# A change to a kernel

A Trainium2 kernel in Tile. Each change is traced through the code before it is run; then its result is given, and at the end why.

## The inputs

From the reference program:

~~~python
D_MODEL = 1024
BATCH = 1
SEQ = 512
DEPTH = 1
D_CONV = 1024
CONV_K = 31
D_RNN = 1280
LRU_HEADS = 16
LRU_BLOCK = D_RNN // LRU_HEADS
LRU_CONV_K = 4
LRU_C = 8.0
D_FF = ((int(math.ceil(8 * D_MODEL / 3)) + 255) // 256) * 256
IN_SPLITS = (2 * D_CONV, D_RNN, D_RNN, D_MODEL, D_MODEL)
D_IN = sum(IN_SPLITS)
EPS = 1e-6
kernel_name = "hybrid_conformer_conv_rglru_gated_block"
_drawn_inputs = setup_inputs
def setup_inputs(seed: int = 0) -> dict:
    key = jax.random.key(seed)
    ks = jax.random.split(key, 32)
    f32 = jnp.float32
    L = DEPTH
    def nrm(k, shape, fan_in, scale=1.0):
        return jax.random.normal(k, shape, f32) * (scale * fan_in ** -0.5)
    def small(k, shape, s=0.02):
        return jax.random.normal(k, shape, f32) * s
    x = jax.random.normal(ks[0], (BATCH, SEQ, D_MODEL), f32)
    a0 = jax.random.uniform(ks[16], (L, D_RNN), f32, 0.9, 0.999)
    lru_lambda = jnp.log(a0) - jnp.log1p(-a0)
    return {
        "x": x,
        "norm1_g": 1.0 + small(ks[1], (L, D_MODEL)),
        "w_in": nrm(ks[2], (L, D_MODEL, D_IN), D_MODEL),
        "b_in": small(ks[3], (L, D_IN)),
        "conv_dw_w": nrm(ks[4], (L, CONV_K, D_CONV), CONV_K),
        "conv_dw_b": small(ks[5], (L, D_CONV)),
        "conv_ln_g": 1.0 + small(ks[6], (L, D_CONV)),
        "conv_ln_b": small(ks[7], (L, D_CONV)),
        "conv_w_out": nrm(ks[8], (L, D_CONV, D_MODEL), D_CONV),
        "conv_b_out": small(ks[9], (L, D_MODEL)),
        "lru_conv_w": nrm(ks[10], (L, LRU_CONV_K, D_RNN), LRU_CONV_K),
        "lru_conv_b": small(ks[11], (L, D_RNN)),
        "lru_wa": nrm(ks[12], (L, LRU_HEADS, LRU_BLOCK, LRU_BLOCK), LRU_BLOCK),
        "lru_ba": small(ks[13], (L, D_RNN)),
        "lru_wx": nrm(ks[14], (L, LRU_HEADS, LRU_BLOCK, LRU_BLOCK), LRU_BLOCK),
        "lru_bx": small(ks[15], (L, D_RNN)),
        "lru_lambda": lru_lambda,
        "lru_w_out": nrm(ks[17], (L, D_RNN, D_MODEL), D_RNN),
        "w_mix_out": nrm(ks[18], (L, D_MODEL, D_MODEL), D_MODEL),
        "norm2_g": 1.0 + small(ks[19], (L, D_MODEL)),
        "ffn_w1": nrm(ks[20], (L, D_MODEL, D_FF), D_MODEL),
        "ffn_w3": nrm(ks[21], (L, D_MODEL, D_FF), D_MODEL),
        "ffn_w2": nrm(ks[22], (L, D_FF, D_MODEL), D_FF),
        "norm_f_g": 1.0 + small(ks[23], (D_MODEL,)),
    }
def setup_inputs(seed=0):
    import zlib
    import numpy as np
    out = dict(_drawn_inputs(seed))
    spreads = {}
    factors = {'norm1_g': 5.179,
     'b_in': 2.971,
     'conv_dw_b': 16.362,
     'conv_ln_g': 40.078,
     'conv_ln_b': 42.212,
     'conv_b_out': 30.379,
     'lru_conv_b': 11.073,
     'lru_ba': 41.321,
     'lru_bx': 35.742,
     'norm2_g': 16.303,
     'norm_f_g': 24.489}
    for name, (base, spread) in spreads.items():
        noise = np.random.default_rng([zlib.crc32(name.encode()), seed]).standard_normal(out[name].shape)
        drawn = base * np.exp(spread * noise) if base else spread * noise
        out[name] = __import__('jax').numpy.asarray(drawn.astype(out[name].dtype))
    for name, factor in factors.items():
        out[name] = (out[name] * factor).astype(out[name].dtype)
    return out
~~~

## The kernel

This version passes the check below. Parts that the changes do not touch are left out, as marked.

~~~python
from contextlib import ExitStack, nullcontext
import concourse.bass as bass
import concourse.tile as tile
from concourse import bass_isa, mybir
from concourse.masks import make_identity
from concourse._compat import with_exitstack
F32 = mybir.dt.float32
F32R = mybir.dt.float32r
AF = mybir.ActivationFunctionType
ALU = mybir.AluOpType
P = 128
T = 512
D = 1024
# ... lines 14 to 17 left out
KL = 4
# ... lines 19 to 21 left out
NT = T // P
ND = D // P
NR = DR // P
NF = DF // P
SLOTS, SHORT = 61, 5
RAW = 8
HL = 5
AHEAD = 4
WARM, WARM_LATER = 13, 5
PACK = HB // 2
ROWS_G = HB + PACK
MEAN_LAG, LAG = 12, 9
LANE_IN, LANE_OUT, XB_LAG, STEP_ROOM, LOAD_AHEAD, GATE_LAG = 3, 0, 1, 8.3, 2, 2
PIECES = 3
SEVEN = (1, 2, 3, 4, 5, 6, 7, 8, 9, 10)
BEGUN, BEGUN_LATER = (1, 2), (3,)
STORED = BEGUN + BEGUN_LATER
OUT_SUMS_OF = 2
# ... lines 40 to 46 stand in the diff
    ("norm1_g", 8), ("b_in", 52), ("conv_dw_b", 8), ("conv_ln_g", 8), ("conv_ln_b", 8),
    ("conv_b_out", 8), ("lru_conv_b", 10),
    ("lru_lambda", 10), ("norm2_g", 8), ("lru_conv_w", 40),
    ("conv_dw_w", 248),
]
def head_rows(h):
    c0, c1, out = HB * h, HB * h + HB, []
    while c0 < c1:
        n = min(c1, P * (c0 // P + 1)) - c0
        out.append((c0 // P, c0 % P, c0 - HB * h, n))
# ... lines 57 to 59 left out
def tile_block(ctx, tc, a, out):
# ... lines 61 to 63 left out
    raws = pool("raws", RAW)
# ... lines 65 to 67 left out
    def tiles(tag, bufs):
        p_ = pool(tag, bufs)
        return lambda name, dtype=F32: p_.tile([P, T], dtype, tag=tag, name=name)
    longt, shortt = tiles("long", SLOTS), tiles("short", SHORT)
    def pairt(name, dtype=F32R):
        return longt(f"{name}h", dtype), longt(f"{name}l", dtype)
    def bank(name):
        return psum.tile([P, T], F32, tag="mm", name=name)
    def bank2(name):
        return psum2.tile([P, T], F32, tag="cv", name=name)
    vec, act, pe, pool_e = nc.vector, nc.scalar, nc.tensor, nc.gpsimd
    add = lambda o, x, y: vec.tensor_tensor(out=o, in0=x, in1=y, op=ALU.add)
    plus_on = lambda eng, o, x, y: eng.tensor_tensor(out=o, in0=x, in1=y, op=ALU.add)
    newest = {}
    put_off = []
    SYNC = mybir.DependencyInfo(mybir.DependencyClass.Sync, mybir.DependencyReason.DATA)
    def sub(eng, o, x, y):
        return eng.tensor_tensor(out=o, in0=x, in1=y, op=ALU.subtract)
    def split_to(h, l, full, eng, copy=act.copy):
        copy(h, full)
        if eng is None:
            put_off.append((l, full, h.bitcast(F32)))
            return h, l
        last = sub(eng, l, full, h.bitcast(F32))
        newest["sub" if eng is pool_e else "low"] = last.ins
        return h, l
    def first_parts(h, l, full):
        act.copy(h[:, :T], full[:, :T])
        pool_e.tensor_copy(h[:, T:], full[:, T:])
        for cs in (slice(0, T), slice(T, 2 * T)):
            newest["sub"] = sub(pool_e, l[:, cs], full[:, cs], h[:, cs].bitcast(F32)).ins
        return h, l
    def copy_halves(h, full):
        act.copy(h[:, :T], full[:, :T])
        act.copy(h[:, T:], full[:, T:])
    def lows_put_off(behind):
# ... lines 104 to 106 left out
    def split(name, full, eng, p_=None, copy=act.copy):
        p_ = p_ or pairt(name)
        return split_to(*p_, full, eng, copy)
# ... lines 110 to 113 left out
    def wchunk(key, src, kt, cols, where="hl", lo=pool_e, after=None):
        chunks.append((key, src, kt, cols, where, lo, after))
    def load_chunk(i):
        key, src, kt, cols, where = chunks[i][:5]
# ... lines 118 to 120 left out
        raw = raws.tile([P, 1024], F32, tag="raw", name=f"raw_{key}")
# ... lines 122 to 129 left out
    def emit_chunk():
        key, src, kt, cols, where, lo, after = chunks[emitted[0]]
        if emitted[0] not in loaded_raw:
            load_chunk(emitted[0])
        raw = loaded_raw.pop(emitted[0])
# ... lines 135 to 159 left out
    def weights(key, ahead=AHEAD):
        i = next(i for i, c in enumerate(chunks) if c[0] == key)
        emit_to(i + 1 + ahead)
        newest["at"] = i
        return held.pop(key)
# ... lines 165 to 167 left out
    GLU, RX, RG, GA, GB = 0, 16, 26, 36, 44
    gate_view = lambda v: v.rearrange("p (g e m n) -> p g e m n", g=2, e=2, m=2)
    def gate_chunk(q):
        def load(raw):
            v = gate_view(raw[:, :640])
            for g, name in enumerate(("lru_wa", "lru_wx")):
                w = a[name][0, 2 * q : 2 * q + 2]
                nc.sync.dma_start(v[PACK:ROWS_G, g, :, 0, :], w.rearrange("h r c -> r h c"))
                nc.sync.dma_start(v[:PACK, g].rearrange("p e m n -> p (e m) n"), w.rearrange("h (m r) c -> r (h m) c", m=2))
# ... lines 177 to 180 left out
            newest["sub"] = pool_e.tensor_copy(y_[:PACK, :, :, 1, :], x[:PACK, :, :, 1, :]).ins
        wchunk(f"gate{q}", load, 1, 640, where="gate", after=below)
    ORDER = """u0 u1 rx0 rx1 gb0 rx2 u2 gb1 h0 rx3 h1 h2 u3 rx4 h3 u4 h4 gb2 h5 rx5 h6 rg0 rx6 h7 u5 rx7 h8 gb3 rg1 rg2 rx8 h9 h10 rg3 gb4 u6 h11 rx9 h12 u7 h13 gb5 rg4 rg5 rg6 ga0 gb6 h14 ga1 gb7 ga2 rg7 h15 ga3 rg8 ga4 ga5 rg9 ga6 ga7""".split()
    ORDER = [(t.rstrip("0123456789"), int(t.lstrip("abcdefghijklmnopqrstuvwxyz"))) for t in ORDER]
    for kind, j in ORDER:
        if kind == "h":
            if j % 2 == 0:
                gate_chunk(j // 2)
        elif kind == "u":
            w_in_chunk(GLU + j)
            w_in_chunk(GLU + 8 + j)
        elif kind not in ("r", "g"):
            w_in_chunk({"rx": RX, "rg": RG, "gb": GB, "ga": GA}[kind] + j)
    lru_out = a["lru_w_out"][0].rearrange("(k p) n -> p k n", p=P)
    for j in range(8):
# ... lines 196 to 205 stand in the diff
            self.step = step or 1
            self.tile = lambda k, i: k + kh * i if self.step == 1 else 2 * k + i
            self.parts = {n: [None] * kh for n in parts}
            self.all_sums = {n: dram.tile([P, kh, T], F32, tag=f"{name}{n}", name=f"{name}{n}") for n in IN_PLACE if n not in parts}
            self.sums = {(n, k): v[:, k, :] for n, v in self.all_sums.items() for k in range(kh)}
# ... lines 211 to 217 stand in the diff
            def chunk(key, of):
                def load(raw_t):
                    for i, q in enumerate(of):
                        nc.sync.dma_start(raw_t[:, i * T : (i + 1) * T], quarter(*q))
                for i, q in enumerate(of):
                    self.at[q] = (f"{name}{key}", i)
                wchunk(f"{name}{key}", load, len(of), T, lo=None if key in put_off else pool_e if key in on_pool else lo)
            for p_ in (("b11", "t1", "b21"), ("t2", "t3", "b22"), ("t4",)):
                p_ = [n for n in p_ if n not in parts]
                for k in range(kh):
                    if len(p_) % 2 and k % 2 == 0:
                        chunk(f"{p_[-1]}_{k}", [(p_[-1], i) for i in (k, k + 1) if i < kh])
                    if len(p_) > 1:
                        chunk(f"{p_[0]}_{k}", [(n, k) for n in p_[:2]])
        def order(self):
            return [self.tile(k, i) for k in range(self.kh) for i in range(2)]
        def get(self, k, *names, ahead=AHEAD):
            out = []
            for n in names:
                if n in self.parts:
                    out.append(self.parts[n][k])
                    continue
                key, i = self.at[n, k]
                if key not in self.loaded:
                    self.loaded[key] = weights(key, ahead)
                h, l = self.loaded[key]
# ... lines 244 to 264 stand in the diff
    f_sums = {k: dram.tile([P, 2, 2, 1024], F32, tag=f"fs{k}", name=f"fs{k}") for k in STORED}
    def f_quarter(n, k, w_, c0, c1):
        c, j = 4 * (int(n[1]) - 1), 2 * k + int(n[2]) - 1
        return w_[:, c + c0 : c + c1, j * P : (j + 1) * P]
    WHERE = {
        "b21": ("b2", 0, True), "b22": ("b2", 1, False), "t2": ("t0", 0, True),
        "t1": ("t0", 1, False), "t3": ("t1", 1, True), "t4": ("t1", 0, False),
    }
    def f_both(n, k, lo=vec):
        def load(raw_t):
            for i, w_ in enumerate((w1, w3)):
                if n[0] == "b":
                    src = f_quarter(n, k, w_, 0, 4)
                else:
                    c, e, _ = WHERE[n]
                    src = f_sums[k][:, i, int(c[1]), :].rearrange("p (k n) -> p k n", k=4)[:, :, e * P : (e + 1) * P]
                newest["any"] = nc.sync.dma_start(raw_t[:, i * T : (i + 1) * T].rearrange("p (k n) -> p k n", k=4), src).ins
        wchunk(f"f{n}_{k}", load, 8, P, lo=lo)
    def f_fly(k):
        q = {}
        def new(n):
            q[n] = raw_t = raws.tile([P, 1024], F32, tag="raw", name=f"raw_f{n}_{k}")
            for i, w_ in enumerate((w1, w3)):
                src = f_quarter(n, k, w_, 0, 4)
                newest["any"] = nc.sync.dma_start(raw_t[:, i * T : (i + 1) * T].rearrange("p (k n) -> p k n", k=4), src).ins
            return raw_t
        def first():
            raw_t = new("b11")
# ... lines 293 to 302 left out
        for n, load, after in (
            ("b11", first, None), ("b21", lambda: new("b21"), None), ("b22", lambda: new("b22"), sums_32),
            ("t2", lambda: q["b11"], sums_14), ("t1", lambda: q["b22"], None), ("t3", lambda: q["b12"], None), ("t4", lambda: q["b21"], None),
        ):
            wchunk(f"f{n}_{k}", None, 8, P, where=load, lo=vec, after=after)
    def f_chunks(k, some=("b2", "t0", "t1")):
        for n in some:
            for i, w_ in enumerate((w1, w3)):
                if n == "b2":
                    src = w_[:, 4:8, 2 * k * P : 2 * (k + 1) * P]
                else:
                    src = f_sums[k][:, i, int(n[1]), :].rearrange("p (k n) -> p k n", k=4)
# ... lines 315 to 318 left out
    def piece_load(name, halves, queue=nc.sync):
        raw = raws.tile([P, 1024], F32, tag="raw", name=f"fws{name}")
        n = 1024 // len(halves)
        for h, src in enumerate(halves):
            queue.dma_start(raw[:, h * n : h * n + n].rearrange("p (e n) -> p e n", n=256), src)
        return raw
    def piece_sums(raw, dest, eng):
        of = raw.rearrange("p (h k e n) -> p h e k n", h=2, k=2, e=2)
        q11, q12, q21, q22 = (of[:, h, e] for h in range(2) for e in range(2))
# ... lines 328 to 331 left out
    def piece_store(raw, dest, queue=nc.sync):
        dest = dest.rearrange("p m k n -> p (m k) n")
        return queue.dma_start(dest, raw.rearrange("p (m n) -> p m n", n=256))
    def make_f_sums():
# ... lines 336 to 338 left out
        while todo or sums_due or stores_due:
# ... lines 340 to 344 left out
            if todo and n >= next_at and len(sums_due) + len(stores_due) + (n < stored[0] + STORED_LAG) < PIECES:
                next_at += SUMS_STEP
                name, halves, dest = todo.pop(0)
                with tc.issue_after(newest["load"]):
                    raw = piece_load(name, halves)
                def sums(raw=raw, dest=dest, own=n >= SUMS_OWN):
                    with tc.issue_after(newest["sub"]) if n < len(ORDER) else nullcontext():
                        piece_sums(raw, dest, pool_e if n < len(ORDER) else vec)
                        if own:
                            piece_store(raw, dest, pool_e)
                            return
                    def stores():
                        with tc.issue_after(newest["load"]):
                            piece_store(raw, dest)
                    stores_due.append((emitted[0] + STORE_LAG, stores))
                sums_due.append((n + SUMS_LAG, sums))
            n += 1
            yield
    def dram_sums(quarter, sums):
        b11, b12, b21, b22 = (quarter(i, h) for i in range(2) for h in range(2))
        t1, t2, t3, t4 = (sums[n] for n in ("t1", "t2", "t3", "t4"))
# ... lines 366 to 381 stand in the diff
    for k in BEGUN:
        f_both("t4", k, vec if k == BEGUN[0] else pool_e)
    for k in range(KF):
        if k in BEGUN + BEGUN_LATER:
            f_both("b22", k)
            f_chunks(k, ("t0",))
            f_both("t3", k)
        elif k in SEVEN:
            f_fly(k)
        else:
            for j in (2 * k, 2 * k + 1):
                wchunk(f"f1_{j}", w1[:, :, j * P : (j + 1) * P], ND, P, lo=vec if j else pool_e)
                wchunk(f"f3_{j}", w3[:, :, j * P : (j + 1) * P], ND, P, lo=vec)
# ... lines 395 to 398 left out
    outq = Quartered("o", a["ffn_w2"][0].rearrange("(k p) n -> p k n", p=P), NF // 2, vec, step=2, on_pool=("t4_6",))
# ... lines 400 to 404 left out
    at, col, parts = 0, {}, []
    for name, n in ROWS:
        col[name] = at
        src = a[name]
        src = src.rearrange("l k (c p) -> (l k c) p", p=P) if len(src.shape) == 3 else src.rearrange("l (c p) -> (l c) p", p=P)
# ... lines 410 to 422 left out
    def load_rows(i, queue=nc.sync):
        lo, m, src = parts[i]
        b, r = row_at(lo)
        queue.dma_start(rowt[b][r : r + m, :P], src)
    x_nat = a["x"].rearrange("b (t p) d -> p (b t) d", p=P)
    WIDE = 3
    wide = [raws.tile([P, 1024], F32, tag="raw", name=f"x{t}") for t in range(WIDE)]
# ... lines 430 to 452 left out
        for _ in range(n):
# ... lines 454 to 467 left out
    def pc(name, i):
        return par[:, col[name] + i : col[name] + i + 1]
    def mm3(ps, ws, xs, lo_last=False):
        n = 3 * len(ws)
        i = 0
        three = [((wh, xh), (wh, xl), (wl, xh)) for (wh, wl), (xh, xl) in zip(ws, xs)]
        if lo_last:
            three = [q[:2] for q in three] + [q[2:] for q in three]
        for l, r in (q for qs in three for q in qs):
            pe.matmul(ps, l, r, start=i == 0, stop=i == n - 1)
            i += 1
    def w_tiles(key, kt, ahead=AHEAD):
        h, l = weights(key, ahead)
        return [(h[:, k, :], l[:, k, :]) for k in range(kt)]
# ... lines 482 to 484 left out
        vec.tensor_scalar(out=ss[:, 0:1], in0=ss[:, 0:1], scalar1=1.0 / D, scalar2=EPS, op0=ALU.mult, op1=ALU.add)
# ... lines 486 to 506 left out
        cs = slice(hf * 256, hf * 256 + 256)
# ... lines 508 to 519 left out
    def turn_rows(t, ps, at=0, n=None):
# ... lines 521 to 524 left out
    def turned_parts(hf, ps, some=range(ND)):
        cs = slice(hf * 256, hf * 256 + 256)
# ... lines 527 to 533 left out
    def parts_of(pair_tiles, cs=slice(0, T)):
# ... lines 535 to 540 left out
        vec.tensor_tensor_reduce(out=shortt(f"n1j{t}1"), in0=xt[t][1], in1=xt[t][1], scale=1.0 / D, scalar=EPS, op0=ALU.mult, op1=ALU.add, accum_out=ss[:, 1:2])
# ... lines 542 to 548 left out
        vec.tensor_scalar(out=xt[t][0][:, cs], in0=xt[t][0][:, cs], scalar1=r, scalar2=None, op0=ALU.mult)
# ... lines 550 to 556 left out
    HALVES = [slice(0, 256), slice(256, 512)]
# ... lines 558 to 563 left out
        _, ws, ps = early[0]
        order = [(0, 0), (0, 1), (1, 0), (0, 2), (1, 1), (0, 3), (1, 2), (2, 0), (2, 1), (2, 2), (0, 4), (2, 3), (1, 3), (0, 5)]
# ... lines 566 to 577 left out
        _, ws, ps = early[i]
# ... lines 579 to 582 left out
        mm3(early[i][2], early[i][1], parts_of(h1p), lo_last=True)
    ET = mybir.EngineType
    with tc.manual_schedule(engines={ET.PE, ET.Activation, ET.DVE, ET.SP, ET.Pool}):
# ... lines 586 to 591 left out
        r1 = first_sums(1)
# ... lines 593 to 609 left out
        r2 = half_sum(2)
# ... lines 611 to 615 left out
        r3 = rstd_begin(xt[3][0], junk[0])
# ... lines 617 to 620 left out
        r3 = rstd_end(r3, xt[3][1], junk[1])
# ... lines 622 to 634 left out
        for m, n in ((GLU, 16), (GB, 8)):
            cols = par[:, col["b_in"] + m : col["b_in"] + m + n]
# ... lines 637 to 643 left out
    def decay_rates():
        lam = par[:, col["lru_lambda"] : col["lru_lambda"] + NR]
        ps = bank("sm")
        neg, ab, inv, po = (ps[:, i * NR : i * NR + NR] for i in range(4))
        lo, e, s, s2 = (sm[:, i, :] for i in range(4))
        vec.tensor_scalar(out=neg, in0=lam, scalar1=-1.0, scalar2=None, op0=ALU.mult)
        vec.tensor_tensor(out=ab, in0=lam, in1=neg, op=ALU.max)
        vec.tensor_scalar(out=lo, in0=neg, scalar1=0.0, scalar2=None, op0=ALU.max)
        act.activation(e, ab, AF.Exp, scale=-1.0)
        act.activation(inv, e, AF.Copy, bias=2.0)
        vec.reciprocal(inv, inv)
        vec.tensor_tensor(out=s, in0=inv, in1=e, op=ALU.mult)
        act.activation(s2, s, AF.Square)
        n_terms = 9
        act.activation(po, s2, AF.Copy, scale=1.0 / (2 * n_terms - 1))
        for k in range(n_terms - 2, 0, -1):
            vec.scalar_tensor_tensor(out=po, in0=po, scalar=1.0 / (2 * k + 1), in1=s2, op0=ALU.add, op1=ALU.mult)
        vec.scalar_tensor_tensor(out=po, in0=po, scalar=1.0, in1=s, op0=ALU.add, op1=ALU.mult)
        vec.scalar_tensor_tensor(out=po, in0=po, scalar=2.0, in1=lo, op0=ALU.mult, op1=ALU.add)
        vec.tensor_scalar(out=c8, in0=po, scalar1=-LRU_C / 2, scalar2=None, op0=ALU.mult)
        vec.tensor_scalar(out=c4, in0=po, scalar1=-LRU_C / 4, scalar2=None, op0=ALU.mult)
    def b_in(m):
        return pc("b_in", m)
    ready = {m: ps for m, _, ps in early}
    def in_mm(m):
        if m in ready:
            return ready.pop(m)
        ws = w_tiles(f"in{m}", ND, 0)
# ... lines 672 to 678 stand in the diff
        return pc("conv_dw_w", (KC - 1 - s) * 8 + c)
    def conv_lane(k):
        for c in range(k, 8, 2):
            while len(u) <= c:
                yield False
            acc = bank2(f"cv{c}")
            act.activation(acc, u[c], AF.Identity, scale=dw(c, 0), bias=pc("conv_dw_b", c))
            for _ in range(LANE_IN):
                yield False
            for s in range(1, KC):
                vec.scalar_tensor_tensor(out=acc[:, s:], in0=u[c][:, : T - s], scalar=dw(c, s), in1=acc[:, s:], op0=ALU.mult, op1=ALU.add)
                yield True
            if len(ended) == 1:
                total.append(longt("lnmt"))
            if ended:
                vec.tensor_tensor(out=total[0], in0=total[0] if len(ended) > 1 else ended[0], in1=acc, op=ALU.add)
            ended.append(u[c])
            yield len(ended) > 1
            for _ in range(LANE_OUT):
                yield False
            act.copy(u[c], acc)
            yield False
    def column_sums(name, tot):
# ... lines 702 to 707 stand in the diff
        yield True
        for _ in range(MEAN_LAG):
            yield True
        act.activation(mean, sums, AF.Copy, scale=1.0 / DC)
        yield True
        tot = longt("lnvt")
        for c in range(8):
            sub(vec, u[c], u[c], mean)
            q = tot if c == 0 else shortt(f"sq{c}")
            act.activation(q, u[c], AF.Square)
            yield True
            if c:
                vec.tensor_tensor(out=tot, in0=tot, in1=q, op=ALU.add)
                yield True
        sums = column_sums("lnvs", tot)
        yield True
        for _ in range(LAG):
            yield True
        rs = bank2("lnvp")
        act.activation(rs, sums, AF.Sqrt, scale=1.0 / DC, bias=eps_t)
# ... lines 728 to 739 stand in the diff
        for _ in range(4 * len(lanes)):
            lane = lanes.pop(0)
            made = next(lane, None)
            if made is not None:
                lanes.append(lane)
            if made:
                return True
            if not lanes:
                break
        return not lanes and next(norm, False)
    def run_beside(n):
        for _ in range(n):
# ... lines 752 to 754 left out
    def later(steps, after=0):
        held_back.append([at_step[0] + after, steps])
    def run_due():
# ... lines 758 to 760 left out
        while active:
            for entry in list(active):
                wait = next(entry[1], None)
                if wait is None or wait:
                    active.remove(entry)
                if wait:
                    held_back.append([at_step[0] + wait, entry[1]])
# ... lines 768 to 775 left out
    def step(base, j):
        ps = in_mm(base + j)
        at_step[0] += 1
        room[0] = min(room[0], 0) + STEP_ROOM
        return ps
# ... lines 781 to 789 left out
        act.activation(pv, pv, AF.Identity, scale=0.5, bias=b_in(GLU + j))
        sg = shortt(f"sg{j}")
        act.activation(sg, pg, AF.Tanh, scale=0.5, bias=b_in(GLU + 8 + j))
# ... lines 793 to 798 left out
        act.activation(ps, ps, AF.Identity, bias=b_in(RX + j))
        o = longt(f"xb{j}")
        lw = lambda s: pc("lru_conv_w", (KL - 1 - s) * NR + j)
        act.activation(o, ps, AF.Identity, scale=lw(0), bias=pc("lru_conv_b", j))
# ... lines 803 to 837 left out
        for g, ps in enumerate(banks):
# ... lines 839 to 851 left out
    def head_mms(h):
        if h % 2 == 0:
            head_chunk[0] = gate_view(weights(f"gate{h // 2}", 0))
        assert h in gathered
        banks = []
# ... lines 857 to 866 left out
        act.activation(A, th, AF.Exp, scale=c8[:, j : j + 1], bias=c8[:, j : j + 1])
        act.activation(r_, th, AF.Tanh, scale=c4[:, j : j + 1], bias=c4[:, j : j + 1])
# ... lines 869 to 873 left out
        act.activation(A, r_, AF.Copy, bias=1.0)
# ... lines 875 to 880 left out
        to = min(newest["at"] + AHEAD, emitted[0] + 2)
# ... lines 882 to 888 left out
    def recur(j):
        A, m2 = rec.pop(j)
        mu = bank(f"mu{j}")
        act.activation(mu, m2, AF.Sqrt, scale=-0.0625)
        yield 0
        yield 0
        yield 0
        tt(out=mu, in0=xb[j], in1=mu, op=ALU.mult)
        yield 0
# ... lines 898 to 911 stand in the diff
        while j not in scanned:
            yield 1
        act.activation(ps, ps, AF.Gelu_apprx_tanh, bias=b_in(RG + j))
        yield 0
        yield 0
        tt(out=ps, in0=xb[j], in1=ps, op=ALU.mult)
        yield 0
        p_ = pairt(f"y{j}")
        act.copy(p_[0], ps)
        yield 0
        yield 0
        room[0] -= 1.2
        sub(vec, p_[1], ps, p_[0].bitcast(F32))
# ... lines 925 to 935 stand in the diff
                run_beside(2)
                emit_to(emitted[0] + 2)
                continue
            if kind == "u":
                pv = step(GLU, j)
                end_step()
                later(glu(j, pv, step(GLU + 8, j)), 1)
            elif kind == "rx":
                later(rx(j, step(RX, j)), 1)
            elif kind == "rg":
                later(rg(j, step(RG, j)), 1)
# ... lines 947 to 953 stand in the diff
            end_step()
        while held_back:
            at_step[0] += 1
            run_due()
    for j in range(8):
# ... lines 959 to 975 stand in the diff
            k, i = (j % self.kh, j // self.kh) if self.q.step == 1 else divmod(j, 2)
            if i == 0:
                self.uv.append((longt(f"{self.name}u{k}"), longt(f"{self.name}v{k}")))
            for dst, cs in zip(self.uv[k], HALVES):
                make(cs, dst[:, HALVES[i]])
            if i:
                self.waiting.append((k, *self.uv[k]))
                self.release(self.kept)
        def release(self, keep=0):
            while len(self.waiting) > keep:
                self.pair(*self.waiting.pop(0))
        def pair(self, k, ua, va):
            n = self.name
            u_ = split(f"{n}us{k}", ua, vec)
            s1 = shortt(f"{n}s1{k}")[:, LO]
            sub(vec, s1, va[:, LO], va[:, HI])
            sp = longt(f"{n}s1p{k}", F32R)
            split_to(sp[:, LO], sp[:, HI], s1, vec)
            e = longt(f"{n}e{k}")
            sub(vec, e[:, HI], ua[:, LO], va[:, LO])
            sub(vec, va[:, LO], s1, ua[:, LO])
            add(e[:, LO], ua[:, HI], va[:, LO])
            self.ops.append((u_, sp, e, va))
        def product(self, banks, i, x_, w_, start, stop, again=False, cs=slice(0, T)):
            (xh, xl), (wh, wl) = x_, w_
            ts = slice(i * P, (i + 1) * P)
            for n, (l_, r_) in enumerate(((xh, wh), (xh, wl), (xl, wh))):
                pe.matmul(banks[i][:, cs], l_[:, ts], r_[:, cs], start=start and n == 0, stop=stop and n == 2, skip_group_check=again)
        def run(self, sums, begun, end):
            n, kh, get = self.name, self.kh, self.q.get
            quarter = lambda p_, cs: tuple(v[:, cs] for v in p_)
            plus = lambda t, h, b_: add(sums[t][h], b_, sums[t][h])
            less = lambda t, h, b_: sub(vec, sums[t][h], sums[t][h], b_)
            late, last_sum = [], None
            def split_late():
                k = len(late)
                if k < kh:
                    late.append((split(f"{n}eb{k}", self.ops[k][2], vec), split(f"{n}vb{k}", self.ops[k][3], vec)))
            r1, r2 = ([bank(f"{n}{r}{i}") for i in range(2)] for r in ("r1", "r2"))
            r5 = [bank2(f"{n}r5{i}") for i in range(2)]
            for k in range(kh):
                wb21, wb11, wt1 = get(k, "b21", "b11", "t1")
                u_, sp, e, va = self.ops[k]
                todo = [(r1, quarter(u_, LO), wb11), (r2, quarter(u_, HI), wb21), (r5, (sp[:, LO], sp[:, HI]), wt1)]
                ends = k == kh - 1
                order = [(r, i) for i in range(2) for r in (0, 1)] + [(2, 0), (2, 1)] if ends and not self.behind else [(r, i) for r in range(3) for i in range(2)]
                for r, i in order:
                    self.product(todo[r][0], i, *todo[r][1:], k == 0, ends)
                    if ends and r < 2:
                        last_sum = plus(i, 0, todo[r][0][i]).ins
                if k >= self.lag:
                    with tc.issue_after(last_sum) if last_sum and self.behind else nullcontext():
                        split_late()
                begun(k)
            r7, r2 = ([bank(f"{n}{r}{i}") for i in range(2)] for r in ("r7", "r3"))
            def second(k, wb22, wt2, wt3):
                e, va = late[k]
                todo = [(r7, quarter(e, HI), wt3), (r1, quarter(va, LO), wt2), (r2, quarter(e, LO), wb22)]
                ends = k == kh - 1
                order = [(r, i) for i in range(2) for r in (1, 2)] + [(0, 0), (0, 1)] if ends else [(r, i) for r in range(3) for i in range(2)]
                for r, i in order:
# ... lines 1037 to 1043 stand in the diff
                if k == 0 or k == kh - 2:
                    lows_put_off(newest["low"] if k else last_sum)
                if k == 0:
                    for i in range(2):
                        plus(i, 1, r5[i])
                        plus(2 + i, 1, r5[i])
# ... lines 1050 to 1071 stand in the diff
    xs = []
    f_full = []
    def full(dst, c, cs):
        newest["full"] = pool_e.tensor_tensor(out=dst, in0=h2p[c][0][:, cs].bitcast(F32), in1=h2p[c][1][:, cs].bitcast(F32), op=ALU.add).ins
    def mix_end(second, plus, less, r1, r2, r7, third):
        sc = [[longt(f"xs{t}{h}") for h in range(2)] for t in range(NT)]
        xs.extend(sc)
        begun = [rstd_begin(x2[t][0], sc[t][0], False) for t in range(2)]
        def scale(t, i, r):
            newest["scaled"] = vec.tensor_scalar(out=sc[t][i], in0=x2[t][i], scalar1=r, scalar2=None, op0=ALU.mult).ins
        def scaled(t, h, some=(0, 1)):
            r = rstd_end(begun[t], x2[t][h], sc[t][h])
# ... lines 1084 to 1088 left out
        with tc.manual_schedule(engines={ET.PE, ET.Activation, ET.DVE}):
# ... lines 1090 to 1107 left out
            for c in range(ND):
                f_full.append(longt(f"hf{c}"))
                full(f_full[c][:, LO], c, LO)
            for i in range(2):
                less(2 + i, 1, r7[i])
                plus(2 + i, 0, r7[i])
            begun.extend(rstd_begin(x2[t][1], sc[t][1]) for t in (2, 3))
            emit_to(emitted[0] + 1)
            for i in range(2):
                plus(2 + i, 0, r1[i])
            for t in (2, 3):
                scaled(t, 0)
    m7.run(x2, lambda k: None, mix_end)
    o7 = Sevenfold(outq, LATE_LAG)
    def ffn_out(j, p1, p3):
        s_ = shortt(f"si{j}")
        act.activation(s_, p1, AF.Silu)
        def make(cs, dst):
            newest["now"] = vec.tensor_tensor(out=dst, in0=s_[:, cs], in1=p3[:, cs], op=ALU.mult).ins
        o7.tile(j, make)
    f_in = {n: [] for n in ("s1", "s2", "s3", "s4")}
    f_in["a11"] = parts_of(h2p[:4], LO)
    f_in["a12"], f_in["a22"] = (parts_of(h2p[4:], cs) for cs in HALVES)
    h2 = parts_of(h2p)
    def f_inputs():
        for k in range(4):
            a1, a2 = f_full[k], f_full[k + 4]
            full(a1[:, HI], k, HI)
            full(a2[:, HI], k + 4, HI)
            g = [longt(f"hs{k}_{i}") for i in range(2)]
            s1, s2, s3, s4 = (v[:, cs] for v in g for cs in HALVES)
# ... lines 1139 to 1145 left out
    def f_product(k, got, ps, x_, w_, again=False, ahead=AHEAD, between=None):
# ... lines 1147 to 1182 left out
    class Seven:
        def __init__(self, k):
            self.k, self.got, self.c21 = k, {}, None
            self.uv = longt(f"ou{k}"), longt(f"ov{k}")
# ... lines 1187 to 1193 left out
        def copy(self):
            self.c11 = shortt(f"c11_{self.k}")
            left_over(act.copy(self.c11, self.r1).ins)
# ... lines 1197 to 1213 left out
        def rest(self):
# ... lines 1215 to 1244 left out
            o7.waiting.append((k, u_, v_))
# ... lines 1246 to 1287 left out
        o7.kept = KEPT.get(k, 0)
# ... lines 1289 to 1303 left out
    x2 = [[longt(f"x2b{t}{h}") for h in range(2)] for t in range(NT)]
    gf = pairt("gf", F32)
    o_nat = out.rearrange("b (t p) d -> p (b t) d", p=P)
    def loads(k):
        o7.release(max(len(o7.waiting) - 1, 0))
# ... lines 1309 to 1323 left out
        vec.tensor_scalar(out=o[1], in0=o[1], scalar1=r, scalar2=None, op0=ALU.mult)
# ... lines 1325 to 1328 left out
        split = ks[-2]
        to = lambda cs, b_: add(x2[3][0][:, cs], b_[:, cs], x2[3][0][:, cs])
# ... lines 1331 to 1370 left out
        kh, hold = outq.kh, 5
# ... lines 1372 to 1415 left out
~~~

## The check

Each version is built for the chip and then run in the instruction-level simulator with its race detector on. The run must end, and the outputs must be finite and agree with the reference within bounds. A version can fail by a data race, a semaphore race, a deadlock, NaN or inf, wrong values, a read of memory that it has not written, or a refusal by the build. The simulator fills memory that was never written with NaN and refuses most reads of bytes that still belong to an earlier tile. Tile gives a tile its slot at its first write; tiles of one tag take their slots in the order in which the code first writes them, while other ready work may be reordered; a deadlock over slots is found when the kernel is built.

## Change 1, to the kernel above

~~~diff
--- before.py
+++ after.py
@@ -40,7 +40,8 @@
 SUMS_AT, SUMS_STEP, SUMS_LAG, STORE_LAG = 3, 5, 2, 2
 STORED_LAG = 3
 SUMS_OWN = 40
-LO_BY_DVE = 6
+LO_BY_DVE = 8
+MID_AT, MID_STEP = 60, 4
 MIX_LATE_LAG, LATE_LAG = 2, 8
 KEPT = {2: 1, 3: 2, 4: 3, 5: 4, 6: 5, 7: 6, 8: 7, 9: 7, 10: 7}
 ROWS = [
@@ -196,10 +197,25 @@
         for hf in range(2):
             wchunk(f"lo{j}_{hf}", lru_out[:, 5 * hf : 5 * hf + 5, j * P : (j + 1) * P], 5, P, lo=vec if j < LO_BY_DVE else pool_e)
     conv_out = a["conv_w_out"][0].rearrange("(k p) n -> p k n", p=P)
-    for j in [0, 4, 1, 5, 2, 6, 3, 7]:
-        wchunk(f"co{j}", conv_out[:, :, j * P : (j + 1) * P], ND, P, lo=vec)
     dram = ctx.enter_context(tc.tile_pool(name="dram", bufs=1, space=bass.MemoryType.DRAM))
     IN_PLACE = ("t2", "t1", "t4", "t3")
+    CO_PAIRS = ((0, 1), (3, 2))
+    co_sums = {n: dram.tile([P, 2, 4, 2 * P], F32, tag=f"co{n}", name=f"co{n}") for n in IN_PLACE}
+    def co_quarter(n, g):
+        if n[0] == "t":
+            assert "co" in sums_made
+            return co_sums[n][:, g]
+        k = CO_PAIRS[g][int(n[2]) - 1]
+        c = 4 * (int(n[1]) - 1)
+        return conv_out[:, c : c + 4, 2 * k * P : 2 * (k + 1) * P]
+    CO_ORDER = [(n, g) for of in (("b11", "b21"), ("b22", "t2", "t1", "t3", "t4")) for g in range(2) for n in of]
+    CO_BY_POOL = ()
+    def co_chunk(n, g):
+        def load(raw_t):
+            newest["load"] = newest["any"] = nc.sync.dma_start(raw_t.rearrange("p (k n) -> p k n", k=4), co_quarter(n, g)).ins
+        wchunk(f"co{n}_{g}", load, 4, 2 * P, lo=pool_e if (n, g) in CO_BY_POOL else vec)
+    for n, g in CO_ORDER:
+        co_chunk(n, g)
     class Quartered:
         def __init__(self, name, w, kh, lo, parts=(), step=None, on_pool=(), put_off=()):
             self.name, self.w, self.kh = name, w, kh
@@ -211,7 +227,7 @@
             self.at = {}
             def quarter(n, k):
                 if n[0] == "t":
-                    assert self is mixq or out_made
+                    assert self.name in sums_made
                     return self.sums[n, k]
                 i, h = int(n[1]) - 1, int(n[2]) - 1
                 return w[:, self.tile(k, i), h * T : (h + 1) * T]
@@ -244,21 +260,7 @@
                 out.append((h[:, i, :], l[:, i, :]))
             return out
         loaded = {}
-        def make_sums(self, k):
-            q = [raws.tile([P, 1024], F32, tag="raw", name=f"{self.name}ws{k}_{i}") for i in range(2)]
-            for i, v in enumerate(q):
-                nc.sync.dma_start(v, self.w[:, self.tile(k, i), :])
-            (q11, q12), (q21, q22) = ((v[:, :T], v[:, T:]) for v in q)
-            add(q22, q22, q12)
-            add(q12, q12, q11)
-            add(q11, q22, q11)
-            add(q21, q21, q11)
-            for n, v in (("t1", q12), ("t2", q11), ("t3", q22), ("t4", q21)):
-                if n in self.parts:
-                    self.parts[n][k] = split(f"{self.name}{n}{k}", v, vec)
-                else:
-                    nc.sync.dma_start(self.sums[n, k], v)
-    mixq = Quartered("mx", a["w_mix_out"][0].rearrange("(k p) n -> p k n", p=P), ND // 2, vec, ("t1", "t4"), put_off=("b22_2",))
+    mixq = Quartered("mx", a["w_mix_out"][0].rearrange("(k p) n -> p k n", p=P), ND // 2, vec, step=2, on_pool=("t4_0",), put_off=("b22_2",))
     w1 = a["ffn_w1"][0].rearrange("(k p) n -> p k n", p=P)
     w3 = a["ffn_w3"][0].rearrange("(k p) n -> p k n", p=P)
     KF = NF // 2
@@ -366,16 +368,27 @@
         copy = lambda o, x: pool_e.dma_start(o, x)
         plus = lambda o, x: pool_e.dma_start(o, x, accum_op=ALU.add)
         return [(copy, t1, b11), (plus, t1, b12), (copy, t3, b12), (plus, t3, b22), (copy, t2, t3), (plus, t2, b11), (copy, t4, t2), (plus, t4, b21)]
+    def sums_jobs(q, of):
+        rows = q.w.rearrange("p (k i) n -> p i k n", i=2)
+        jobs = []
+        for k0 in range(0, q.kh, of):
+            ks = slice(k0, min(k0 + of, q.kh))
+            jobs.append(dram_sums(lambda i, h: rows[:, i, ks, h * T : (h + 1) * T], {n: v[:, ks, :] for n, v in q.all_sums.items()}))
+        return jobs
+    def mid_sums():
+        co_jobs = [dram_sums(lambda i, h: co_quarter(f"b{i + 1}{h + 1}", g), {n: v[:, g] for n, v in co_sums.items()}) for g in range(2)]
+        for name, of in (("co", co_jobs), ("mx", sums_jobs(mixq, 2))):
+            for start, dst, src in (one for step in zip(*of) for one in step):
+                with tc.issue_after(newest["sub"]):
+                    start(dst, src)
+                yield
+            sums_made.append(name)
     def out_sums():
-        rows = outq.w.rearrange("p (k i) n -> p i k n", i=2)
-        jobs = []
-        for k0 in range(0, KF, OUT_SUMS_OF):
-            ks = slice(k0, min(k0 + OUT_SUMS_OF, KF))
-            jobs.append(dram_sums(lambda i, h: rows[:, i, ks, h * T : (h + 1) * T], {n: v[:, ks, :] for n, v in outq.all_sums.items()}))
+        jobs = sums_jobs(outq, OUT_SUMS_OF)
         for start, dst, src in (one for of in zip(*jobs) for one in of):
             tc.add_manual_dep(start(dst, src).ins, newest["low"].name, SYNC, reason="paced")
             yield
-        out_made.append(True)
+        sums_made.append("o")
     for k in BEGUN:
         for n in ("b11", "b21"):
             f_both(n, k, pool_e if (n, k) == ("b11", 2) else None if k == BEGUN[0] else vec)
@@ -672,7 +685,7 @@
         ps = bank(f"z{m}")
         mm3(ps, ws, h1)
         return ps
-    u, un, lanes, held_back = [], [], [], []
+    u, lanes, held_back = [], [], []
     ended, total = [], []
     at_step, room = [0], [0]
     def dw(c, s):
@@ -702,6 +715,31 @@
         sums = longt(name)
         pool_e.partition_all_reduce(sums, tot, P, bass_isa.ReduceOp.add)
         return sums
+    LO, HI = HALVES
+    ya_in = {n: [] for n in ("a11", "a12", "a22", "s1", "s2", "s3", "s4")}
+    packed = []
+    def ya_parts(c):
+        if c < 4:
+            if c % 2 == 0:
+                packed.append(pairt(f"un{c}"))
+            cs = HALVES[c % 2]
+            h, l = (v[:, cs] for v in packed[-1])
+            ya_in["a11"].append(split_to(h, l, u[c][:, LO], vec))
+        else:
+            p_ = split(f"un{c}", u[c], vec)
+            for n, cs in (("a12", LO), ("a22", HI)):
+                ya_in[n].append(tuple(v[:, cs] for v in p_))
+    def ya_sums(k):
+        a1, a2 = u[k], u[k + 4]
+        sub(vec, a2[:, HI], a1[:, HI], a2[:, HI])
+        sub(vec, a1[:, HI], a1[:, LO], a1[:, HI])
+        sub(vec, a1[:, LO], a2[:, HI], a1[:, LO])
+        add(a2[:, LO], a2[:, LO], a1[:, LO])
+    def ya_sum_parts():
+        for k in range(4):
+            p1, p2 = (split(f"ys{k}_{i}", u[k + 4 * i], vec) for i in range(2))
+            for n, p_, cs in (("s1", p2, HI), ("s2", p1, LO), ("s3", p1, HI), ("s4", p2, LO)):
+                ya_in[n].append(tuple(v[:, cs] for v in p_))
     def conv_norm():
         mean = bank2("lnmp")
         sums = column_sums("lnms", total[0])
@@ -728,12 +766,15 @@
         vec.reciprocal(rs, rs)
         for _ in range(6):
             yield True
-        for c in range(8):
+        for c in [0, 4, 1, 5, 2, 6, 3, 7]:
             vec.tensor_tensor(out=u[c], in0=u[c], in1=rs, op=ALU.mult)
             yield True
             act.activation(u[c], u[c], AF.Silu, scale=pc("conv_ln_g", c), bias=pc("conv_ln_b", c))
-            un.append(split(f"un{c}", u[c], vec))
+            ya_parts(c)
             yield True
+            if c >= 4:
+                ya_sums(c - 4)
+                yield True
     lanes += [conv_lane(0), conv_lane(1)]
     norm = conv_norm()
     def beside_one():
@@ -898,14 +939,19 @@
         room[0] -= 2
         vec.tensor_tensor_scan(xb[j], A, mu, 0.0, op0=ALU.mult, op1=ALU.add)
         scanned.append(j)
-    sgb, sga = [None] * 8, [None] * 8
-    def sig(base, j, ps, dest, name):
-        dest[j] = longt(f"{name}{j}")
-        act.activation(dest[j], ps, AF.Sigmoid, bias=b_in(base + j))
+    sgb, sga = [None] * 4, [None] * 4
+    def by_tokens(j, dest, name):
+        k, i = divmod(j, 2)
+        if dest[k] is None:
+            dest[k] = [longt(f"{name}{k}_{h}") for h in range(2)]
+        return [(dest[k][h][:, HALVES[i]], HALVES[h]) for h in range(2)]
+    def sig(j, ps):
+        for o, cs in by_tokens(j, sga, "sga"):
+            act.activation(o, ps[:, cs], AF.Sigmoid, bias=b_in(GA + j))
         yield 0
     def half_sig(j, ps):
-        sgb[j] = longt(f"sgb{j}")
-        act.activation(sgb[j], ps, AF.Tanh, scale=0.5, bias=b_in(GB + j))
+        for o, cs in by_tokens(j, sgb, "sgb"):
+            act.activation(o, ps[:, cs], AF.Tanh, scale=0.5, bias=b_in(GB + j))
         yield 0
     y = [None] * NR
     def rg(j, ps):
@@ -925,11 +971,14 @@
         y[j] = p_
     f_todo = [f_piece(k, i, c) for k in STORED for i in range(2) for c in range(2)]
     f_sums_steps = make_f_sums()
-    out_made = []
+    sums_made = []
+    mid_steps = mid_sums()
     out_steps = out_sums()
     with tc.manual_schedule(engines={ET.PE, ET.Activation, ET.DVE, ET.SP}):
-        for kind, j in ORDER:
+        for n, (kind, j) in enumerate(ORDER):
             next(f_sums_steps, None)
+            if n >= MID_AT:
+                next(mid_steps, None)
             if kind == "u" and j < EARLY:
                 for _ in glu(j, in_mm(GLU + j), in_mm(GLU + 8 + j)):
                     pass
@@ -947,7 +996,7 @@
             elif kind == "gb":
                 later(half_sig(j, step(GB, j)), 1)
             elif kind == "ga":
-                later(sig(GA, j, step(GA, j), sga, "sga"), 1)
+                later(sig(j, step(GA, j)), 1)
             elif kind == "h":
                 later(heads(j, head_mms(j)))
                 continue
@@ -959,17 +1008,19 @@
         ws = w_tiles(f"lo{j}_0", 5) + w_tiles(f"lo{j}_1", 5)
         ps = bank(f"yb{j}")
         mm3(ps, ws, y)
-        vec.scalar_tensor_tensor(out=sgb[j], in0=sgb[j], scalar=1.0, in1=ps, op0=ALU.add, op1=ALU.mult)
+        for o, cs in by_tokens(j, sgb, "sgb"):
+            vec.scalar_tensor_tensor(out=o, in0=o, scalar=1.0, in1=ps[:, cs], op0=ALU.add, op1=ALU.mult)
         run_beside(7)
         next(f_sums_steps, None)
-        if j in (2, 4, 6):
-            mixq.make_sums(j // 2 - 1)
+        for _ in range(MID_STEP):
+            next(mid_steps, None)
     yb = sgb
+    for _ in mid_steps:
+        pass
     run_beside(1000)
-    LO, HI = HALVES
     class Sevenfold:
-        def __init__(self, q, lag=0, behind=False):
-            self.lag, self.kept, self.behind = lag, 0, behind
+        def __init__(self, q, lag=0, behind=False, ahead=AHEAD):
+            self.lag, self.kept, self.behind, self.ahead = lag, 0, behind, ahead
             self.q, self.uv, self.ops, self.waiting = q, [], [], []
             self.name, self.kh = q.name, q.kh
         def tile(self, j, make):
@@ -1037,7 +1088,7 @@
                     self.product(todo[r][0], i, *todo[r][1:], r != 1 and k == 0, ends, r == 1)
             def third(i, ks, closing=kh - 1, cs=slice(0, T), banks=None, opening=None):
                 for k in ks:
-                    self.product(banks or r1, i, quarter(late[k][1], HI), *get(k, "t4"), k == opening, k == closing, not banks, cs)
+                    self.product(banks or r1, i, quarter(late[k][1], HI), *get(k, "t4", ahead=self.ahead), k == opening, k == closing, not banks, cs)
             for k in range(kh - 1):
                 second(k, *get(k, "b22", "t2", "t3"))
                 split_late()
@@ -1050,22 +1101,66 @@
             act.activation(warm, late[-1][1][0][:, :1].bitcast(F32), AF.Sqrt, scale=0.0, bias=eps_t)
             last = get(kh - 1, "b22", "t2", "t3", ahead=AHEAD - 1)
             end(lambda: second(kh - 1, *last), plus, less, r1, r2, r7, third)
-    m7 = Sevenfold(mixq, MIX_LATE_LAG, True)
-    for n, j in enumerate(mixq.order()):
-        ws = w_tiles(f"co{j}", ND)
-        ps = bank(f"ya{j}")
-        mm3(ps, ws, un)
-        o = sga[j]
-        vec.scalar_tensor_tensor(out=o, in0=ps, scalar=pc("conv_b_out", j), in1=o, op0=ALU.add, op1=ALU.mult)
-        m7.tile(j, lambda cs, dst: add(dst, o[:, cs], yb[j][:, cs]))
-        if n == 0:
-            mixq.make_sums(3)
-        if n == 5:
-            x2 = [[longt(f"x2{t}{h}") for h in range(2)] for t in range(NT)]
-            for t in range(NT):
-                for h in range(2):
-                    nc.sync.dma_start(x2[t][h], x_nat[:, t, h * T : (h + 1) * T])
-        next(f_sums_steps, None)
+    m7 = Sevenfold(mixq, MIX_LATE_LAG, True, AHEAD - 1)
+    def ya_group(g):
+        k1, k2 = CO_PAIRS[g]
+        def product(ps, x_, w_, again=False):
+            h, l = weights(f"co{w_}_{g}")
+            for i in range(2):
+                cols = slice(i * P, i * P + P)
+                for c, (xh, xl) in enumerate(ya_in[x_]):
+                    for m, (lw, rx_) in enumerate(((h, xh), (h, xl), (l, xh))):
+                        pe.matmul(
+                            ps[:, HALVES[i]], lw[:, c, cols], rx_, start=not (again or i or c or m),
+                            stop=bool(i and c == 3 and m == 2), skip_group_check=True,
+                        )
+            return ps
+        def biased(name, ps, k, scale=1.0):
+            o = shortt(f"{name}_{g}")
+            for i in range(2):
+                act.activation(o[:, HALVES[i]], ps[:, HALVES[i]], AF.Identity, scale=scale, bias=pc("conv_b_out", 2 * k + i))
+            return o
+        def mixed(c, k, h):
+            vec.tensor_tensor(out=c, in0=c, in1=sga[k][h], op=ALU.mult)
+            add(yb[k][h], c, yb[k][h])
+        def made(k):
+            m7.uv.append(tuple(yb[k]))
+            m7.waiting.append((k, *yb[k]))
+            m7.release()
+        r1 = product(bank(f"ya1_{g}"), "a11", "b11")
+        c11 = biased("c11", r1, k1)
+        r2 = product(bank(f"ya2_{g}"), "a12", "b21")
+        add(c11, r2, c11)
+        mixed(c11, k1, 0)
+        yield
+        r3 = product(bank(f"ya3_{g}"), "s4", "b22")
+        product(r1, "s2", "t2", True)
+        q = biased("q", r1, k2, -1.0)
+        r5 = product(bank2(f"ya5_{g}"), "s1", "t1")
+        add(q, r5, q)
+        c12 = shortt(f"c12_{g}")
+        add(c12, r3, q)
+        mixed(c12, k2, 0)
+        r7 = product(bank(f"ya7_{g}"), "s3", "t3")
+        sub(vec, q, q, r7)
+        mixed(q, k2, 1)
+        made(k2)
+        c21 = biased("c21", r7, k1)
+        product(r1, "a22", "t4", True)
+        add(c21, r1, c21)
+        mixed(c21, k1, 1)
+        made(k1)
+        yield
+    groups = [ya_group(g) for g in range(2)]
+    for g in groups:
+        next(g)
+    ya_sum_parts()
+    next(groups[0])
+    x2 = [[longt(f"x2{t}{h}") for h in range(2)] for t in range(NT)]
+    for t in range(NT):
+        for h in range(2):
+            nc.sync.dma_start(x2[t][h], x_nat[:, t, h * T : (h + 1) * T])
+    next(groups[1])
     for _ in f_sums_steps:
         pass
     h2p = [pairt(f"h2{c}") for c in range(ND)]
~~~

### Trace

1. Hunks in order.
 - Constants: `LO_BY_DVE` 6 to 8; `MID_AT, MID_STEP = 60, 4` are new.
 - The `co{j}` chunks become quarter chunks of 4 x 256 columns, with DRAM tiles `co_sums` and the map `CO_PAIRS`.
 - `Quartered`: the assert reads `sums_made`, `make_sums` goes, and `mixq` takes `step=2` with no `parts`.
 - `sums_jobs` and `mid_sums` issue Pool DMAs that form the sums; `out_sums` reuses `sums_jobs`.
 - `ya_parts`, `ya_sums` and `ya_sum_parts` build operands in the tag `long`; `conv_norm` calls the first two in the order 0,4,1,5,...
 - `sga`/`sgb` become four pairs of tiles, stored by token half.
 - The loop drives `mid_steps`.
 - `Sevenfold` gains `ahead`; `ya_group` replaces the loop that called `m7.tile`.

2. Question: are the `t` quarters loaded before `sums_made` holds "co"? The order list holds 8+8+10+10+8+16 = 60 entries, so n ends at 59 and `if n >= MID_AT` never fires. The `lo` loop therefore does all the pacing: 8 trips of 4 steps, 32 in all. "co" has 2 jobs of 8 DMAs, 16 yields, and its append happens at the 17th `next`, on trip j = 4. On trip 7 `w_tiles("lo7_1")` asks for four chunks ahead, which are b11_0, b21_0, b11_1 and b21_1. Even a load lead of two more would reach only b22_0 and t2_0, and trip 7 comes after trip 4. The exact lead lies in left-out lines, but nothing printed brings it earlier. "mx" is appended in `for _ in mid_steps: pass`, before any group runs.

3. Question: do the accumulating DMAs race? The Trainium skill's DMA page says an accumulate reads its destination and writes it later, and that an earlier access of the same bytes must be waited for through its semaphore. Here the destinations are pool tiles (`co_sums[n][:, g]` and `all_sums[:, ks, :]`), whose accesses Tile records, so the copy and the following plus on t1 get a wait. `issue_after(newest["sub"])` only adds an order on the Pool queue. Source and destination shapes agree: [P,4,256] for co, [P,2,512] for mx. The accumulates are issued from Pool, the queue that page requires.

4. Question: do the seven products give the right block? Take A as tokens by channels and B as the weight. `ya_sums` leaves, in place: s1 = a21-a22, s3 = a11-a21, s2 = s1-a11, s4 = a12+s2. The DRAM jobs give t1 = b11+b12, t3 = b12+b22, t2 = t3+b11, t4 = t2+b21.
 - c11 = a11·b11 + a12·b21, correct.
 - c12 = -(a11·b11 + s2·t2) + s1·t1 + s4·b22. The a11·b11 coefficient is -1 +1(s2) -1(s1) +1(s4)... expanded: s2·t2 brings +a11·(b11+b12+b22) after the minus, s4·b22 brings -a11·b22, so a11·b12 remains. For a12 only s4 gives a12·b22. The terms in a21-a22 are -s1·t2 + s1·t1 + s1·b22 = 0. Correct.
 - c22 = q - s3·t3: the a11 part is b12+b22-(b12+b22) = 0; a21 gives -t2+t1+t3 = b12; a22 gives t2-t1 = b22. Correct.
 - c21 = a11·b11 + s2·t2 + s3·t3 + a22·t4: a11 gives b11-t2+t3 = 0, a21 gives t2-t3 = b11, a22 gives -t2+t4 = b21. Correct.
 The views in `ya_in` name the same quarters, and `ya_parts(c)` takes the raw parts before `ya_sums(c - 4)` overwrites `u`.

5. Question: does the PSUM use hold? `start=not (again or i or c or m)` is true once per bank. The PSUM page says that start clears the written bits of the whole bank in the quadrants written, so the first matmul into `HALVES[1]` overwrites. With `again=True` no bits are cleared, and r1 accumulates s2·t2 and then a22·t4 as step 4 requires. r1 is read by `biased` before each, and Tile orders that. The vector operations have at most one PSUM tensor input: `add(c11, r2, c11)`, `sub(vec, q, q, r7)`.

6. Layout of the gates. `by_tokens` puts channel tile j = 2k+i in `dest[k][h][:, HALVES[i]]`. `biased` writes tile 2k+i in `HALVES[i]` with bias column 2k+i, so `mixed` multiplies matching channels and tokens. `mixed(c11, k1, 0)`, `(c12, k2, 0)`, `(q, k2, 1)` and `(c21, k1, 1)` each touch their own tile.

7. Question: does `m7` receive its blocks in the order that its weights assume? Formerly `tile` ran through `mixq.order()`, so the blocks filled in the order 0,1,2,3. Now `made(k)` does `m7.waiting.append((k, *yb[k]))` and then `m7.release()`, with keep = 0, so `pair` runs at once. `pair` uses k in tile names only and ends with `self.ops.append((u_, sp, e, va))`. The place in `ops` is therefore the order of the calls.

8. Run by hand. The first `next(g)` on each group makes nothing. `next(groups[0])`, with `k1, k2 = CO_PAIRS[0] = (0, 1)`, calls `made(k2)` = made(1) and then `made(k1)` = made(0). `next(groups[1])`, with (3, 2), calls made(2) and then made(3). So `ops` holds blocks [1, 0, 2, 3].

9. The consumer is `run`: `get(k, "b21", "b11", "t1")` beside `self.ops[k]`. `get` looks up `self.at[n, k]`, and the chunk came from `quarter`, rows `self.tile(k, i)` = 2k+i, or from `self.sums[n, k]` = `v[:, k, :]`. Trip 0: weight rows 0..255 meet `ops[0]`, channels 256..511. Trip 1: rows 256..511 meet channels 0..255. Trips 2 and 3 agree. `late` is filled from `self.ops[k]` too, so `second` and `third` carry the same swap. No line sorts `ops` or maps k.

10. Effect: the contraction of the mixing product pairs half of the 1024 channels with the wrong weight rows. The values are finite and of the usual size, so the error in `x2` is as large as the mixed term itself, and it passes through the FFN to the output.

11. Could something stop the run earlier? The names `sums_made` and `mid_steps` are set before first use, and "mx" and "o" match the assert. `t4_0` and `b22_2` are real chunk keys: with all four sums in DRAM, (`t2`,`t3`,`b22`) has three members, so `b22` is chunked at k = 0 and 2. For the slots of `long` at the second half of group 0: un 8 (the four packed tiles are last read in the first halves), ys 16, sga 8, yb 8, plus 8 from two pairs and 8 for x2, about 56 of 61, with sga tiles going free meanwhile. It is tight, and the pools' other tenants are partly left out, so a deadlock stays only possible.

12. Weighing: the swapped blocks of step 9 are certain on every schedule; a slot deadlock is merely possible. The forecast is a run that ends with finite outputs that differ from the reference.

Verdict before the run: it gives wrong values (chance of passing: 4 in 100).

### Result

The version read memory that it had not written, or went out of bounds.

~~~text
RuntimeError: Attempt to read data for sbuf tensor hl_fb21_1_4485 (id: 565) accessed memory that's potentially conflicting with
  - hl_mxb22_2_4288 (line 145, id: 533)
~~~

## Trying a fix

The message says that a read of `hl_fb21_1` met bytes still belonging to `hl_mxb22_2`. `f_both` gives both k = 1 chunks `lo=None`, so their low halves wait for `lows_put_off`. The printed `run` calls it after `second(0)` and `second(2)`. Counting mx chunks from 0, `mxt2_2` was 8 and `fb21_1` 11, within `AHEAD` = 4. Without `parts` there are 14 mx chunks: `mxt2_2` is 10, `fb11_1` 14 and `fb21_1` 15. The latter comes only with `mxt4_0` (12, lead 3), so its low half likely misses the last timely flush. Changing `mixq` set this off. The repair can write that half at emission; Pool, already used for the next chunk, leaves the DVE order alone. Steps 8 and 9 also hold: with `ops` filled by append, the blocks have to be made in the order 0, 1, 2, 3, and `CO_PAIRS` can do that.

~~~diff
--- before.py
+++ after.py
@@ -200,5 +200,5 @@
     dram = ctx.enter_context(tc.tile_pool(name="dram", bufs=1, space=bass.MemoryType.DRAM))
     IN_PLACE = ("t2", "t1", "t4", "t3")
-    CO_PAIRS = ((0, 1), (3, 2))
+    CO_PAIRS = ((1, 0), (3, 2))
     co_sums = {n: dram.tile([P, 2, 4, 2 * P], F32, tag=f"co{n}", name=f"co{n}") for n in IN_PLACE}
     def co_quarter(n, g):
@@ -392,5 +392,5 @@
     for k in BEGUN:
         for n in ("b11", "b21"):
-            f_both(n, k, pool_e if (n, k) == ("b11", 2) else None if k == BEGUN[0] else vec)
+            f_both(n, k, pool_e if (n, k) in (("b21", BEGUN[0]), ("b11", 2)) else None if k == BEGUN[0] else vec)
     for k in BEGUN:
         f_both("t4", k, vec if k == BEGUN[0] else pool_e)
~~~

The low half of `fb21_1` is now written when the chunk is emitted, while `fb11_1`, chunk 14, still meets the flush after `second(2)`. `CO_PAIRS` moves weight columns, bias and gates together, so `ops` becomes 0, 1, 2, 3 and matches the mixing weights. No tile is added, so slot totals stay. The remaining risks are a wait placed by left-out lines on Pool and a fault further into the FFN; a pass is more likely than not. Chance of passing: 77 in 100.

The patched version passed the check.

The run confirms the two edits together; no chip ran the patched version. The Pool edit cures the missing low half: the low part of `fb21_1` is now written at emission. It gives up having that subtraction put off. The `CO_PAIRS` edit restores the block order; neither edit was run alone. The try's "likely misses the last timely flush", like its forecast's Pool risk, rests partly on left-out lines.

## Why change 1 failed

A low part that is put off exists only once a `lows_put_off` call follows the chunk's emission, so emission has to come before the last flush that precedes the read. That follows from `split_to`, which only appends to `put_off` when `eng is None`. Before the change `t1` and `t4` were `parts` of `mixq`; its shorter list let the look-ahead at k = 2 reach both put-off FFN chunks.

For the second fault: `run` pairs `self.ops[k]` with weight block k, so blocks have to be appended in the order 0, 1, 2, 3. The old loop over `mixq.order()` gave that order.

A chip would be harmed by the missing low too: the product would take another weight's bytes, by an amount not run.

The trace in hindsight. No step visited `put_off`. Step 2 counted the look-ahead only to meet the `sums_made` assert, and step 11 used `b22_2` only as a legal key. That the lows are still flushed in time after the chunk list grew was assumed unchecked. Numbering the new `mixq` chunks against the look-ahead and `if k == 0 or k == kh - 2` would have shown `fb21_1` one place too late.

Steps 7 to 9 found a second fault, and the printed lines bear it out. Its effect on the values was not run, since this read stopped the version first; the patched version does not have it. Step 12 was wrong to forecast a run that ends: the missing low comes from program order and not from the schedule, as far as the printed lines show, and the checker refuses the read before any comparison.

In step 4 the tally "-1 +1(s2) -1(s1) +1(s4)" is false, as s1 holds no a11 and s4 meets only b22. For a11·b11 the right count is -1 from the first product and +1 from -s2·t2; the step's conclusion stands.

To carry over. When a change lengthens or reorders a chunk list that is consumed with a look-ahead, or alters the look-ahead, number the chunks anew and check that each one whose low part is put off is still emitted before the last flush that precedes its read.
